# A change to a kernel

A Trainium2 kernel in raw Bass. Each change is traced through the code before it is run; then its result is given, and at the end why.

## The inputs

From the reference program:

~~~python
D_MODEL = 2048
BATCH = 1
SEQ = 256
DEPTH = 1
CONV_CH = 1024
CONV_K = 31
N_HEADS = 8
QK_NOPE = 128
QK_ROPE = 64
V_HEAD = 128
QK_HEAD = QK_NOPE + QK_ROPE
Q_LORA = 768
KV_LORA = 512
ATTN_CH = N_HEADS * V_HEAD
MIX_WIDTH = CONV_CH + ATTN_CH
IN_COLS = 2 * CONV_CH + Q_LORA + KV_LORA + QK_ROPE
ROPE_THETA = 10000.0
Q_BLOCK = 128
D_FF = ((8 * D_MODEL // 3 + 255) // 256) * 256
EPS = 1e-6
POOL_WIDTH = D_MODEL // 2
POOL_WINDOWS = (2, 4, 8, 16)
POOL_GROUP = POOL_WIDTH // len(POOL_WINDOWS)
LRU_WIDTH = D_MODEL // 2
LRU_HEADS = 8
LRU_HEAD_DIM = LRU_WIDTH // LRU_HEADS
CONV_WIDTH = 4
LRU_C = 8.0
MIX_WIDTH_2 = POOL_WIDTH + LRU_WIDTH
IN_PROJ_WIDTH = POOL_WIDTH + 2 * LRU_WIDTH
PEER_HEADS = 8
PEER_N_KEYS = 128
PEER_N_EXPERTS = PEER_N_KEYS * PEER_N_KEYS
PEER_D_KEY = 256
PEER_HALF = PEER_D_KEY // 2
PEER_TOPK = 16
PEER_CHUNK = 128
_drawn_inputs = setup_inputs
def setup_inputs(seed=0):
    out = dict(first_inputs(seed))
    for name, value in second_inputs(seed + 1).items():
        if name != "x":
            out[name + "_2"] = value
    return out
def setup_inputs(seed=0):
    import zlib
    import numpy as np
    out = dict(_drawn_inputs(seed))
    spreads = {}
    factors = {'conv_ln_b': 3.154,
     'norm1_g_2': 3.928,
     'pool_b_2': 7.617,
     'pool_scale_2': 18.987,
     'conv_b_2': 12.506,
     'gate_a_b_2': 64.0,
     'gate_x_b_2': 50.406,
     'norm2_g_2': 30.272,
     'norm_f_g_2': 7.851}
    for name, (base, spread) in spreads.items():
        noise = np.random.default_rng([zlib.crc32(name.encode()), seed]).standard_normal(out[name].shape)
        drawn = base * np.exp(spread * noise) if base else spread * noise
        out[name] = __import__('jax').numpy.asarray(drawn.astype(out[name].dtype))
    for name, factor in factors.items():
        out[name] = (out[name] * factor).astype(out[name].dtype)
    return out
~~~

## The kernel

This version passes the check below. Parts that the changes do not touch are left out, as marked.

~~~python
from contextlib import ExitStack
import numpy as np
import concourse.bass as bass
from concourse import mybir
ALU = mybir.AluOpType
ACT = mybir.ActivationFunctionType
AX = mybir.AxisListType
F32 = mybir.dt.float32
F32R = mybir.dt.float32r
I32 = mybir.dt.int32
U32 = mybir.dt.uint32
P = 128
S = 256
TT = S // P
D = 2048
DT = D // P
# ... lines 17 to 34 left out
PH = 8
# ... lines 36 to 59 left out
ROWS_AT = {0: range(2), 2: range(2, 4), 8: range(4, 6), 20: range(6, 7), 24: range(7, 9), 31: range(9, 11), 37: range(11, 13),
           43: range(13, ROWS_ALL)}
ROWS_FREE = {2: 1, 8: 2, 20: 4, 24: 5, 31: 6, 37: 7, 43: PH}
def row_buffers():
    before, uses, count, plan = {}, {}, {}, []
    ring, base = [], 0
    for j, what in enumerate(ROW_ORDER):
        if j in ROWS_AT:
            turn = (j - base) % len(ring) if ring else 0
            ring, base = [*ROWS_AT[j], *ring[turn:], *ring[:turn]], j
        b = ring[(j - base) % len(ring)]
# ... lines 71 to 74 left out
        before[b] = (user, count[user])
    return plan
ROW_PLAN = row_buffers()
RING = 4
UNIT = 2048
KU = 8
# ... lines 81 to 83 left out
def unit_plan():
# ... lines 85 to 91 left out
    for name, n, split in seq:
        unit[name], piece[name], plain[name] = len(free), n_piece, n_plain
        for _ in range(n):
            loads.append({"uq": 4}.get(name, 1) + (loads[-RING] if len(loads) >= RING else 0))
# ... lines 96 to 111 left out
PARAM_TILES = (
    (("pre_mix_norm", 16), ("q_norm", 6), ("kv_norm", 4), ("conv_b", 8), ("conv_ln_g", 8), ("conv_ln_b", 8),
# ... lines 114 to 119 left out
def param_columns():
    at, col = {}, 0
    for tile in PARAM_TILES:
        for name, rows in tile:
            at[name] = col
            col += rows
    return at, col
def build(nc, A, out):
    PC, NPARAM = param_columns()
    with ExitStack() as ctx:
# ... lines 130 to 134 left out
        for name, words in (("raw", RING * UNIT), ("whi", 4 * 1024), ("wlo", 4 * 1024), ("xhi", DT * S), ("xlo", DT * S),
                            ("res", DT * S), ("tmp", DT * S), ("mix", DT * S), ("arena", 10240), ("rest", 4736), ("spare", 960)):
# ... lines 137 to 140 left out
        raw = sb("raw", "raw", 0, [P, RING, UNIT])
        whi = sb("whi", "whi", 0, [P, 4, KU, P], F32R)
        wlo = sb("wlo", "wlo", 0, [P, 4, KU, P], F32R)
        x_split = sb("x_split", "xhi", 0, [P, DT, 2, S], F32R)
        xhi, xlo = x_split[:, :, 0, :], x_split[:, :, 1, :]
        res = sb("res", "res", 0, [P, DT, S])
        tmp = sb("tmp", "tmp", 0, [P, DT, S])
        mix = sb("mix", "mix", 0, [P, DT, S])
# ... lines 149 to 174 left out
        conv_a = sb("conv_a", "arena", 0, [P, CT, S])
        conv_u = sb("conv_u", "arena", 2048, [P, CT, CPAD + S])
        q_lat = sb("q_lat", "arena", 4336, [P, QLT, S])
        kv_lat = sb("kv_lat", "arena", 5872, [P, KVT, S])
        k_raw = sb("k_raw", "arena", 6896, [P, S])
        sig = sb("sig", "arena", 7152, [P, 2, 2, S])
        sq_ln = sb("sq_ln", "arena", 2048, [P, CT, S])
        rot = sb("rot", "arena", 7152, [P, HEADS // 2, S])
        mean_b = sb("mean_b", "arena", 8176, [P, S])
        angle = sb("angle", "arena", 8432, [P, S])
        cosT = sb("cosT", "arena", 8688, [P, S])
        sinT = sb("sinT", "arena", 8944, [P, S])
        k_pe = sb("k_pe", "arena", 9200, [P, S])
        q_nope = sb("q_nope", "wlo", 2048, [P, HEADS, S])
        q_pe = sb("q_pe", "whi", 3072, [P, HEADS // 2, S])
        k_nope = sb("k_nope", "xlo", 0, [P, HEADS, S])
        v_tok = sb("v_tok", "xlo", 2048, [P, TT, HEADS * VH])
        h_split = sb("h_split", "arena", 0, [P, HCH, 2, S], F32R)
        hhi, hlo = h_split[:, :, 0, :], h_split[:, :, 1, :]
        silu = sb("silu", "arena", 2 * HCH * S, [P, 2, S])
        hid = sb("hid", "arena", 2 * HCH * S + 2 * S, [P, 2, S])
        LPAD = LCONV - 1
        p_u = sb("p_u", "arena", 0, [P, 8, WMAX + S])
        l_x = sb("l_x", "arena", 2176, [P, 8, LPAD + S])
        l_i = sb("l_i", "arena", 2176, [P, 8, S])
        l_gelu = sb("l_gelu", "arena", 4248, [P, 8, S])
        l_xc = sb("l_xc", "arena", 6296, [P, 8, S])
        win = sb("win", "arena", 8344, [P, WMAX + S])
        win2 = sb("win2", "arena", 8616, [P, WMAX + S])
        edge = sb("edge", "arena", 8888, [P, len(POOL_WINDOWS), WMAX])
        p_d = tmp[:, 0:8, :]
        l_m = tmp[:, 8:16, :]
        l_r = mix[:, 8:16, :]
        acc = sb("acc", "arena", 0, [P, TT, D])
# ... lines 209 to 222 stand in the diff
        work = sb("work", "spare", 0, [P, 2, NKEY])
        cand = sb("cand", "spare", 256, [P, TOPK * TOPK])
        cand2 = sb("cand2", "spare", 512, [P, TOPK * TOPK])
        top_v = sb("top_v", "spare", 768, [P, 2, TOPK])
        top_i = sb("top_i", "spare", 800, [P, 2, TOPK], U32)
        top_f = sb("top_f", "spare", 832, [P, 2, TOPK])
        ctop = sb("ctop", "spare", 864, [P, TOPK])
        cpos = sb("cpos", "spare", 880, [P, TOPK], U32)
        cposi = sb("cposi", "spare", 896, [P, 2, TOPK], I32)
        cposf = sb("cposf", "spare", 928, [P, 2, TOPK])
        pl_all = ctx.enter_context(nc.psum_tensor("pl", [P, 2048], F32))
        pg_all = ctx.enter_context(nc.psum_tensor("pg", [P, 2048], F32))
        pl = [pl_all[:, n * 512:(n + 1) * 512] for n in range(4)]
        pg = [pg_all[:, n * 512:(n + 1) * 512] for n in range(4)]
        def parts(pair):
            v = pl_all[:, pair * 1024:(pair + 1) * 1024].rearrange("p (f h s) -> p f h s", f=2, h=2)
            return v[:, :, 0, :], v[:, :, 1, :]
        z_tok = pg_all
        pnorm = pg[3][:, 0:S]
        x_in = [sem(f"x_in{c}") for c in range(4)]
        x_gain = sem("x_gain")
        x_pairs = sem("x_pairs")
        freq_read = sem("freq_read")
        par_in = sem("par_in")
        pos_in = sem("pos_in")
        slot_full = [sem(f"slot_full{n}") for n in range(RING)]
        w_hi = sem("w_hi")
# ... lines 250 to 296 left out
        z_scaled = sem("z_scaled")
# ... lines 298 to 323 left out
        out2_ready = sem("out2_ready")
        out2_added = sem("out2_added")
# ... lines 326 to 369 left out
        def col(name, t=0, n=1):
            return par[:, PC[name] + t:PC[name] + t + n]
        def conv_tap(k, c):
            return col("conv_w_lo", k * CT + c) if k < 16 else col("conv_w_hi", (k - 16) * CT + c)
        def plain(unit, *shape):
            n = int(np.prod(shape))
            v = raw[:, unit % RING, 0:n]
# ... lines 377 to 385 left out
        def _(sp):
            for c in range(4):
                sp.dma_start(res[:, 4 * c:4 * c + 4, :], A["x"][:, 4 * c:4 * c + 4, :]).then_inc(x_in[c], 16)
            sp.dma_start(par[:], A["par"]).then_inc(par_in, 16)
            def slot_free(unit, i=None, step=0):
                if unit < RING:
                    return
                split, count = FREE[unit - RING]
                s = w_lo if split else plain_used
                if i is None:
                    sp.wait_ge(s, count)
                else:
                    sp.wait_ge(s, i * step + (count - step))
            def split_unit(unit, src, k=KU):
                dst = raw[:, unit % RING, 0:k * CG].rearrange("p (k c) -> p k c", k=k)
                sp.dma_start(dst, src).then_inc(slot_full[unit % RING], 16)
            def block_of(w, k0, k, cols, c=CG):
                return w[0, k0 * P:(k0 + k) * P, cols:cols + c].rearrange("(k p) c -> p k c", p=P)
            def group(unit, w, cols):
                for half in range(2):
                    slot_free(unit + half)
                    split_unit(unit + half, block_of(w, half * KU, KU, cols))
            def groups(unit, n, parts, halves_first=False):
                for m in range(4):
                    j, half = (m % 2, m // 2) if halves_first else (m // 2, m % 2)
                    w, cols, step, k0, k = parts[j]
                    slot_free(unit + m)
                    split_unit(unit + m, block_of(w, k0 + half * k, k, cols), k)
                with sp.Fori(1, n) as i:
                    for j, (w, cols, step, k0, k) in enumerate(parts):
                        for half in range(2):
                            u = unit + 2 * j + half
                            slot_free(u + RING, i, 8)
                            src = w[0, (k0 + half * k) * P:(k0 + (half + 1) * k) * P, bass.ds(i * step + cols, CG)]
                            split_unit(u, src.rearrange("(k p) c -> p k c", p=P), k)
            for u in range(UNIT0["kraw"] + 1):
                slot_free(u)
                sp.dma_start(raw[:, u % RING, :], A["w_in"][u]).then_inc(slot_full[u % RING], 16)
                if u == 3:
                    sp.dma_start(angle[:].bitcast(I32), A["positions"].broadcast_to([P, S])).then_inc(pos_in, 16)
            for n in range(HEADS // 2):
                u = UNIT0["ukv"] + n
                c = 2 * (NOPE + VH)
                slot_free(u)
                sp.dma_start(plain(u, KVT, c), block_of(A["w_ukv"], 0, KVT, n * c, c)).then_inc(slot_full[u % RING], 16)
            for m in range(HEADS):
                u, n, half = UNIT0["uq"] + m, m // 2, m % 2
                slot_free(u)
                w = plain(u, QLT // 2, 2 * QK)
                for a in range(2):
                    for at, c, m in ((a * NOPE, 0, NOPE), (2 * NOPE + a * ROPE, NOPE, ROPE)):
                        src = block_of(A["w_uq"], half * QLT // 2, QLT // 2, (2 * n + a) * QK + c, m)
                        sp.dma_start(w[:, :, at:at + m], src).then_inc(slot_full[u % RING], 16)
            groups(UNIT0["out1"], 4, [(A["w_out"], j * CG, 2 * CG, 0, KU) for j in range(2)], True)
            for j, (t0, n) in enumerate(CHUNKS):
                groups(UNIT0[f"gu{j}"], n // 2, [(A[w], t0 * P, CG, 0, KU) for w in ("w_gate", "w_up")], j == 0)
                groups(UNIT0[f"down{j}"], 4, [(A["w_down"], a * CG, 2 * CG, t0, n // 2) for a in range(2)])
            for m in range(4):
                u = UNIT0["in2a"] + m
                slot_free(u)
                split_unit(u, block_of(A["w_in_2"], m // 2 * KU, KU, IN2_COLS[m % 2]))
            for n in range(2, 8):
                group(UNIT0["in2a"] + 2 * n, A["w_in_2"], IN2_COLS[n])
            for n, w in enumerate(("gate_a_w_2", "gate_x_w_2")):
                u = UNIT0["gates"] + n
                slot_free(u)
                sp.dma_start(plain(u, 8, P), A[w][0].rearrange("h p c -> p h c")).then_inc(slot_full[u % RING], 16)
            for n in range(8, 12):
                if n == 11:
                    u = UNIT0["pool"]
                    slot_free(u)
                    sp.dma_start(plain(u, 4, 2, 2 * P), A["pool_w_2"][0].rearrange("g (k p) c -> p g k c", p=P))\
                        .then_inc(slot_full[u % RING], 16)
                group(in2_unit(n), A["w_in_2"], IN2_COLS[n])
            groups(UNIT0["out2"], 4, [(A["w_out_2"], j * CG, 2 * CG, 0, KU) for j in range(2)])
            sp.wait_ge(lru_y, 8)
# ... lines 462 to 470 stand in the diff
                    sp.wait_ge(wq_used, 3)
                sp.dma_start(wq[m][:].rearrange("p k f c -> p (k f c)"), A["peer_wq_2"][m]).then_inc(wq_in[m], 16)
            sp.wait_ge(z_ready, TT)
            sp.dma_start(gain_d[0:1, :], A["norm_f_g_2"].rearrange("(a n) -> a n", a=1)).then_inc(gain_in, 16)
            for t in range(TT):
                for q in range(4):
                    sp.wait_ge(fin_out, 4 * t + q + 1)
                    sp.dma_start(out[0, t * P:(t + 1) * P, q * 512:(q + 1) * 512], acc[:, t, q * 512:(q + 1) * 512])\
                        .then_inc(stored, 16)
            sp.wait_ge(stored, 4 * 16 * TT)
        @block.gpsimd
        def _(pool):
            steps = [0]
            def link(ins):
                steps[0] += 1
                ins.then_inc(const_step, 1)
                pool.wait_ge(const_step, steps[0])
            nc.gpsimd.memset(ones[:], 1.0).then_inc(const_ready, 1)
            link(nc.gpsimd.memset(ident[:], 0.0))
            nc.gpsimd.affine_select(out=ident[:], in_=ident[:], compare_op=ALU.not_equal, fill=1.0, base=0,
                                    pattern=[[-1, P]], channel_multiplier=1).then_inc(const_ready, 1)
            HR = ROPE // 2
            link(nc.gpsimd.memset(rotT[:], 0.0))
            for c in range(0, P, HR):
                second = c // HR % 2
                cols = rotT[:, c:c + HR]
                last = nc.gpsimd.affine_select(out=cols, in_=cols, compare_op=ALU.not_equal, fill=1.0 if second else -1.0,
                                               base=HR - c if second else -HR - c, pattern=[[-1, HR]], channel_multiplier=1)
# ... lines 499 to 512 left out
            for m, name in enumerate(ADDED):
                sq = {"post": mix, "postf": mix}.get(name)
# ... lines 515 to 550 left out
        def _(pe):
# ... lines 552 to 562 left out
            def wide_total(name):
# ... lines 564 to 568 left out
                last = sq_r[:, 1] if name == "n2" else mix[:, 14:16, :]
# ... lines 570 to 572 left out
            def squares(name, g):
# ... lines 574 to 577 left out
                mm(pnorm, ones[:], tmp[:, 2 * g, :], start=(g == 0), stop=False)
                last = mm(pnorm, ones[:], tmp[:, 2 * g + 1, :], start=False, stop=(g == 7))
                if g == 7:
                    last.then_inc(norm_sum, 1)
            def half_group(first, half, banks, xs=x_split, k=KU, i=None, step=0, arriving=None, step_of=4, apart=True, between=None):
                for f in range(2):
# ... lines 584 to 587 left out
                    for t in range(k):
                        w, x = whi[:, n % 4, t, :], half * k + t
# ... lines 590 to 599 left out
                    for t in range(k):
                        last = mm(banks[f][:, 0:S], wlo[:, n % 4, t, :], xs[:, half * k + t, 0, :], start=False,
# ... lines 602 to 609 left out
            def two_groups(piece, arriving, name, apart=True):
                for x in range(KU):
                    if x % 2 == 0:
                        pe.wait_ge(x_lo, SPLITS[arriving] + x // 2 + 1)
                    for q in range(4):
# ... lines 615 to 617 left out
                        w = whi[:, n % 4, x, :]
# ... lines 619 to 627 left out
                for q in range(4):
                    n = piece + q
                    pe.wait_ge(w_lo, n + 1)
                    for x in range(KU):
                        last = mm(pl[q][:, 0:S], wlo[:, n % 4, x, :], x_split[:, x, 0, :], start=False, stop=False,
# ... lines 633 to 644 left out
            for t in range(12):
# ... lines 646 to 649 left out
                last = mm(pnorm, ones[:], tmp[:, t if t < 10 else t + 2, :], start=(t == 0), stop=(t == 11))
# ... lines 651 to 657 left out
            norm_total(NI["kv"], tmp[:, 6:10, :])
# ... lines 659 to 661 left out
            pe.wait_ge(slot_full[u % RING], landed(u))
            pe.wait_ge(in1_ready, 14)
            for t in range(DT):
                last = mm(pl[2][:, 0:S], plain(u, DT, 2 * ROPE)[:, t, :], mix[:, t, :], start=(t == 0), stop=(t == DT - 1))
            last.then_inc(plain_used, 1)
            norm_total(NI["q"], tmp)
            def keys_values(n):
                u = UNIT0["ukv"] + n
                pe.wait_ge(slot_full[u % RING], landed(u))
# ... lines 671 to 681 left out
            def head_queries(n, half):
                u = UNIT0["uq"] + 2 * n + half
                pe.wait_ge(slot_full[u % RING], landed(u))
# ... lines 685 to 734 left out
            prob = tmp[:, 8:12, :].rearrange("p a b -> p (a b)")
            probT = tmp[:, 12:16, :].rearrange("p a b -> p (a b)")
# ... lines 737 to 810 left out
            for n in range(2):
                u = UNIT0["gates"] + n
                pe.wait_ge(slot_full[u % RING], landed(u))
# ... lines 814 to 819 left out
                              start=True, stop=True)
                last.then_inc(gates_done, 1)
            pe.wait_ge(gates_done, 8)
            pe.sem_inc(plain_used, 2)
            layer(PIECE0["in2b"], 1, in2_ready, 8, apart=False)
            pe.wait_ge(in2_ready, 11)
            group(PIECE0["in2b"] + 8, PAIRS[0], apart=False)
            u = UNIT0["pool"]
            pe.wait_ge(slot_full[u % RING], landed(u))
            pe.wait_ge(gates_ready, 16)
            w = plain(u, 4, 2, 2 * P)
            for g in range(4):
                pe.wait_ge(pool_d, 2 * (g + 1))
                if g >= 3:
                    pe.wait_ge(pool_y, 2 * (g - 2))
                for f in range(2):
                    for k in range(2):
                        last = mm(pg[g % 3][:, f * S:(f + 1) * S], w[:, g, k, f * P:(f + 1) * P], p_d[:, 2 * g + k, :],
                                  start=(k == 0), stop=(k == 1))
                last.then_inc(pool_done, 1)
            pe.wait_ge(pool_done, 4)
            pe.sem_inc(plain_used, 1)
            pe.wait_ge(in2_ready, 12)
            group(PIECE0["in2b"] + 12, PAIRS[1], apart=False)
            pe.wait_ge(out2_ready, 1)
            half_group(PIECE0["out2"], 0, PAIRS[0], arriving="out2")
            half_group(PIECE0["out2"] + 2, 1, PAIRS[0], arriving="out2")
            pe.wait_ge(out2_ready, 2)
# ... lines 848 to 854 stand in the diff
                    if half == 0 and tokens[0] == 0:
                        pe.wait_ge(wq_ready, n + 1)
                    w = wq[2 * n + half]
                    pe.wait_ge(wq_in[2 * n + half], 32 if n else 16)
                    for t in range(KU):
                        for f in range(2):
                            first = half == 0 and t == 0 and f == 0 and tokens[0] == 0
                            last = mm(bank[:, f * S + cols:f * S + cols + width], w[:, t, f, :],
                                      mix[:, half * KU + t, cols:cols + width], start=first,
                                      stop=(half == 1 and t == KU - 1), skip_group_check=True)
                    if half == 1:
                        last.then_inc(done, 1)
            def peer_scores(n, tokens=range(TT)):
                if n == 0 and tokens[0] == 0:
                    pe.wait_ge(q0_ready, 1)
                else:
                    pe.wait_ge(wq_ready, n + 3)
                if n >= 2:
                    pe.wait_ge(sc_ready, 2 * (n - 1))
                for t in tokens:
                    for half in range(2):
                        m = 2 * t + half
                        last = mm(pl[2 + n % 2][:, m * P:(m + 1) * P], qh[:, n % 2, half, t * P:(t + 1) * P],
                                  keysT[:, half * PH + n, :], start=True, stop=True)
                last.then_inc(sc_done, 1)
            def token_rows(t):
                pe.wait_ge(norm_inv, NI["n2"] + 1)
                for m in range(4 * t, 4 * t + 4):
                    f4 = m % 4
                    if m == 4:
                        pe.wait_ge(rstd_tok, 1)
                    elif m == 5:
                        pe.wait_ge(sc_ready, 1)
                    elif m >= 6:
                        pe.wait_ge(tok_r, m - 1)
                    bank = pg[f4] if t == 0 else pl[3 - m % 2]
                    for f in range(4):
                        last = nc.tensor.transpose(bank[:, f * P:(f + 1) * P],
# ... lines 893 to 898 stand in the diff
            for t in range(TT):
                last = nc.tensor.transpose(pl[3][:, t * P:(t + 1) * P], rstd[:, t * P:(t + 1) * P], ident[:])
            last.then_inc(rstd_T, 1)
            token_rows(0)
            token_rows(1)
            queries(0, tokens=(1,))
            queries(1)
            pe.wait_ge(tok_r, 8)
            peer_scores(0, (1,))
            peer_scores(1)
            for n in range(2, PH):
                queries(n)
                if n > 2:
                    peer_scores(n - 1)
            peer_scores(PH - 1)
            def add_row(t, n, k):
                b, use, at, _ = ROW_PLAN[ROW_AT["v", t, n, k]]
                pe.wait_ge(diag_ready, at)
                pe.wait_ge(row_full[b], 16 * use)
                final = t == 1 and (n, k) == (PH - 1, TOPK - 1)
                before_final = t == 1 and (n, k) == (PH - 1, TOPK - 3)
                for q in (0, 1, 2) if final else (3, 0, 1, 2):
                    last = mm(pl[q], diag[:, (at - 1) % 4, :], row[b][:, q * 512:(q + 1) * 512],
                              start=(t == 1 and n == 0 and k == 0),
                              stop=(final or t == 0 and (n, k) == (PH - 1, TOPK - 1) or before_final and q == 3),
                              skip_group_check=True)
                    if final or before_final and q == 3:
                        last.then_inc(last_added, 1)
# ... lines 927 to 948 left out
        def _(act):
            activation = nc.scalar.activation
            def copy(o, i):
                return nc.scalar.activation(o, i, ACT.Copy)
# ... lines 953 to 966 left out
            def weights_hi(unit, piece, k=KU, i=None, step=0, halves=(0, 1), after=None, parts=(0, 1)):
                for half in halves:
                    u = unit + half
                    act.wait_ge(slot_full[u % RING], landed(u) if i is None else i * (2 * step) + landed(u))
                    w = raw[:, u % RING, 0:k * CG].rearrange("p (k f c) -> p k f c", k=k, f=2)
                    for f in parts:
                        n = piece + 2 * half + f
                        if after:
                            act.wait_ge(hi_used, after)
                        elif n >= 4:
                            act.wait_ge(piece_used, n - 3 if i is None else i * step + (n - 3))
                        copy(whi[:, n % 4, 0:k, :], w[:, :, f, :]).then_inc(w_hi, 1)
            def input_hi(ready, gain, unit, piece, after):
                def square(t):
                    activation(tmp[:, t:t + 2, :], res[:, t:t + 2, :], ACT.Square).then_inc(norm_sq, 1)
                for t in range(0, DT, 2):
                    if t >= 12:
                        weights_hi(unit, piece, halves=(0,), after=after, parts=(t // 2 - 6,))
                    act.wait_ge(ready, t // 2 + 1)
                    activation(xhi[:, t, :], res[:, t, :], ACT.Copy, scale=col(gain, t))
                    activation(xhi[:, t + 1, :], res[:, t + 1, :], ACT.Copy, scale=col(gain, t + 1)).then_inc(x_hi, 1)
                    if t < 12:
                        square(t)
                weights_hi(unit, piece, halves=(1,), after=after, parts=(0,))
                square(12)
                square(14)
                weights_hi(unit, piece, halves=(1,), after=after, parts=(1,))
            for c in range(4):
# ... lines 995 to 1000 stand in the diff
                act.wait_ge(norm_out, t + 2)
                copy(xhi[:, t:t + 2, :], mix[:, t:t + 2, :]).then_inc(x_hi, 1)
                if t == 6:
                    weights_hi(UNIT0["in1"], PIECE0["in1"], halves=(0,), parts=(1,))
            weights_hi(UNIT0["in1"], PIECE0["in1"], halves=(1,))
            def in1_out(g):
                act.wait_ge(piece_used, PIECE0["in1"] + 4 * (g + 1))
                a, b = PAIRS[g % 2]
                if g < 8:
                    j = g // 2
                    if g % 2 == 0:
                        dst, fn = conv_a[:, 2 * j:2 * j + 2, :], ACT.Copy
                    else:
                        dst, fn = sig[:, j % 2], ACT.Sigmoid
                        if j >= 2:
                            act.wait_ge(u_ready, j - 1)
                else:
                    j = g - 8
                    dst, fn = (kv_lat[:, 2 * j:2 * j + 2, :] if j < 2 else q_lat[:, 2 * j - 4:2 * j - 2, :]), ACT.Copy
                activation(dst[:, 0, :], a[:, 0:S], fn)
                activation(dst[:, 1, :], b[:, 0:S], fn).then_inc(in1_ready, 1)
            PAIRS = (pl[0:2], pl[2:4])
            for g in range(1, len(IN1_COLS)):
                weights_hi(UNIT0["in1"] + 2 * g, PIECE0["in1"] + 4 * g)
                in1_out(g - 1)
                if g == 2:
                    act.wait_ge(freq_done, 1)
                    copy(small[:, 32:33], pg[0][:, 0:1]).then_inc(freq_read, 1)
                if g == 10:
                    act.wait_ge(in1_ready, 12)
                    norm_squares(NI["kv"], kv_lat, tmp[:, 6:10, :])
                if g == 11:
# ... lines 1033 to 1035 left out
                    activation(cosT[:], cosT[:], ACT.Sin, bias=halfpi[:], scale=-1.0).then_inc(trig_ready, 1)
# ... lines 1037 to 1039 left out
            norm_squares(NI["q"], q_lat, tmp)
# ... lines 1041 to 1058 left out
            score = tmp[:, 0:4, :].rearrange("p a b -> p (a b)")
            prob = tmp[:, 8:12, :].rearrange("p a b -> p (a b)")
            probT = tmp[:, 12:16, :].rearrange("p a b -> p (a b)")
# ... lines 1062 to 1076 left out
            def outputs(hd):
                act.wait_ge(o_done, hd + 1)
                copy(mix[:, 8 + hd, :], pg[1 + hd % 2][:, 0:S]).then_inc(o_ready, 1)
            def conv_out(tiles):
                for c in tiles:
                    activation(mix[:, c, :], conv_a[:, c, :], ACT.Silu, bias=col("conv_ln_b", c)).then_inc(conv_silu, 1)
            def out1_hi(t):
                copy(xhi[:, t:t + 2, :], mix[:, t:t + 2, :]).then_inc(x_hi, 1)
# ... lines 1085 to 1098 left out
            norm_squares(NI["conv"], mix, conv_a)
# ... lines 1100 to 1105 left out
            activation(sq_ln[:, 0:4, :], mix[:, 8:12, :], ACT.Square).then_inc(norm_sq, 1)
# ... lines 1107 to 1125 left out
            activation(sq_ln[:, 4:8, :], mix[:, 12:16, :], ACT.Square).then_inc(norm_sq, 1)
            weights_hi(u + 2, pc + 4, halves=(0,))
            norm_root(NI["attn"])
            for t in range(8, DT, 2):
# ... lines 1130 to 1132 left out
            def gains(a, name, norm, g, i=None):
                done = sq_count(NI[norm], g)
                act.wait_ge(norm_sq, done if i is None else i * 2 + done)
                for f in range(2):
                    t = 2 * g + f
                    if i is None:
                        d, gain = a[:, t, :], col(name, t)
# ... lines 1140 to 1142 left out
                    last = activation(d, d, ACT.Copy, scale=gain)
# ... lines 1144 to 1161 left out
            layer("out1", 4, out1_copied, out1_ready, tmp, mix, lambda: weights_hi(UNIT0["gu0"], PIECE0["gu0"], halves=(0,)))
# ... lines 1163 to 1166 left out
            for c, (t0, n) in enumerate(CHUNKS):
# ... lines 1168 to 1192 left out
                def down_squares(g, i=None):
# ... lines 1194 to 1196 left out
                    activation(two_tiles(mix, g, i), two_tiles(tmp, g, i), ACT.Square).then_inc(norm_sq, 1)
                    gains(tmp, "post_ffn_norm", "postf", g, i)
# ... lines 1199 to 1212 left out
            activation(small[:, 0:8], small[:, 0:8], ACT.Exp, scale=-1.0).then_inc(lam_exp, 1)
# ... lines 1214 to 1223 left out
            for hd in range(8):
# ... lines 1225 to 1227 left out
                activation(l_r[:, hd, :], pg[hd % 3][:, 0:S], ACT.Sigmoid, bias=col("gate_a_b_2", hd)).then_inc(gates_ready, 1)
                activation(l_i[:, hd, :], pg[hd % 3][:, S:2 * S], ACT.Sigmoid, bias=col("gate_x_b_2", hd)).then_inc(gates_ready, 1)
# ... lines 1230 to 1233 left out
            for hd in range(8):
                activation(l_m[:, hd, :], l_r[:, hd, :], ACT.Tanh, scale=small[:, 16 + hd:17 + hd]).then_inc(decay, 1)
            act.wait_ge(decay, 8)
            for hd in range(8):
                activation(l_r[:, hd, :], l_r[:, hd, :], ACT.Exp, scale=small[:, 8 + hd:9 + hd]).then_inc(decay, 1)
# ... lines 1239 to 1247 left out
            for t in range(0, DT, 4):
                act.wait_ge(*((pool_y, t + 4) if t < 8 else (lru_y, t - 4)))
                copy(xhi[:, t:t + 4, :], mix[:, t:t + 4, :]).then_inc(x_hi, 1)
# ... lines 1251 to 1253 left out
            def query_squares(g, i=None):
                act.wait_ge(z_scaled, g + 1 if i is None else i * 2 + (g + 1))
# ... lines 1256 to 1258 left out
                activation(sq_r[:, g % 2], two_tiles(res, g, i), ACT.Square).then_inc(norm_sq, 1)
# ... lines 1260 to 1285 left out
            def gate_exp(t, n):
                act.wait_ge(sel_max, t * PH + n + 1)
                at = t * HROWS + n * TOPK
                g = gate[:, at:at + TOPK]
                activation(g, g, ACT.Exp, scale=small[:, 56 + t:57 + t]).then_inc(sel_exp, 1)
            def gelu_dots(pair):
                act.wait_ge(dot_done, (pair + 1) * 2 * TOPK)
                d = dots[:, pair * 2 * TOPK:(pair + 1) * 2 * TOPK]
                activation(d, d, ACT.Gelu_apprx_tanh).then_inc(act_ready, 1)
            def weight_matrix(t, n, k):
                at = ROW_PLAN[ROW_AT["v", t, n, k]][2]
                if k <= 1:
                    act.wait_ge(weight_ready, t * PH // 2 + n // 2 + 1)
                if at > 4:
                    act.wait_ge(row_added, at - 4)
                c = t * HROWS + n * TOPK + k
                activation(diag[:, (at - 1) % 4, :], ident[:], ACT.Copy, scale=dots[:, c:c + 1]).then_inc(diag_ready, 1)
            def final_root(t):
                act.wait_ge(fin_inv, t + 1)
                activation(small[:, 36 + t:37 + t], small[:, 34 + t:35 + t], ACT.Sqrt).then_inc(fin_rstd, 1)
            query_copy(0, (0,), q0_done, q0_ready)
            score_copy(0, (0,))
            act.wait_ge(rstd_T, 1)
            copy(small[:, 56:56 + TT], pl[3][:, 0:TT * P].rearrange("p (t c) -> p t c", t=TT)[:, :, 0]).then_inc(rstd_tok, 1)
            for m in range(8):
                act.wait_ge(tok_T, m + 1)
                t, f4 = m // 4, m % 4
                copy(acc[:, t, f4 * 512:(f4 + 1) * 512], pg[f4] if t == 0 else pl[3 - m % 2]).then_inc(tok_r, 1)
            query_copy(0, (1,))
            query_copy(1)
            score_copy(0, (1,))
            score_copy(1)
            query_copy(2)
            for n in range(3, PH):
                query_copy(n)
# ... lines 1321 to 1335 stand in the diff
                t, n = divmod(i - LAG, PH)
# ... lines 1337 to 1343 stand in the diff
            for m, q in enumerate((3, 0, 1, 2)):
                act.wait_ge(y_ready, m + 2)
                activation(pl[q], acc[:, 1, q * 512:(q + 1) * 512], ACT.Square, accum_out=small[:, 40 + q:41 + q])\
                    .then_inc(fin_sq, 1)
            final_root(1)
        @block.vector
        def _(dve):
            V = nc.vector
            steps = [0]
            def link(ins):
                steps[0] += 1
                ins.then_inc(dve_step, 1)
                dve.wait_ge(dve_step, steps[0])
            def norm_inverse(n, d):
                dve.wait_ge(norm_sum, n + 1)
                link(V.tensor_scalar(meansq[:], pnorm, 1.0 / d, EPS, ALU.mult, ALU.add))
                if n:
                    dve.wait_ge(norm_rstd, n)
                V.reciprocal(invms[:], meansq[:]).then_inc(norm_inv, 1)
            def norm_scale(n, d):
                norm_inverse(n, d)
                dve.wait_ge(norm_rstd, n + 1)
            def norm_finish(n, src, gain, dst, d):
                norm_scale(n, d)
                for t in range(NORMS[n][1]):
                    V.scalar_tensor_tensor(dst[:, t, :], src[:, t, :], col(gain, t), rstd[:], ALU.mult, ALU.mult)\
                        .then_inc(norm_out, 1)
            def weights_lo(unit, piece, k=KU, i=None, step=0, between=None, halves=(0, 1), early=False, parts=(0, 1)):
                for half in halves:
                    u = unit + half
                    w = raw[:, u % RING, 0:k * CG].rearrange("p (k f c) -> p k f c", k=k, f=2)
                    for f in parts:
                        n = piece + 2 * half + f
                        dve.wait_ge(w_hi, n + 1 if i is None else i * step + (n + 1))
                        if early:
                            dve.wait_ge(piece_used, n - 3)
                        V.tensor_tensor(wlo[:, n % 4, 0:k, :], w[:, :, f, :], whi[:, n % 4, 0:k, :].bitcast(F32), ALU.subtract)\
                            .then_inc(w_lo, 1)
                        if between:
                            between()
            def input_lo(name, src, tiles=range(0, DT, 4)):
                for t in tiles:
                    dve.wait_ge(x_hi, SPLITS[name] + t // 4 + 1)
                    V.tensor_tensor(xlo[:, t:t + 4, :], src[:, t:t + 4, :], xhi[:, t:t + 4, :].bitcast(F32), ALU.subtract)\
                        .then_inc(x_lo, 1)
            TURN = 2 * np.pi
            T1 = 6.28125
            T2 = float(np.float32(np.round((TURN - T1) * 2.0 ** 21) / 2.0 ** 21))
            T3 = float(np.float32(TURN - T1 - T2))
            MAGIC = 1.5 * 2.0 ** 23
            a_ = angle[:]
            s_ = sinT[:]
            c_ = cosT[:]
            for s, n in ((out2_ready, 2), (wq_ready, 2), (in2_ready, 2), (down_ready, 2), (in1_ready, 2), (out1_ready, 2),
                         (gate_scaled, 1), (mul_ready, 1), (hid_lo, 1)):
                dve.sem_inc(s, n)
            V.memset(conv_u[:, :, 0:CPAD], 0.0)
            for c in (2, 3):
                dve.wait_ge(norm_sq, c + 1)
# ... lines 1403 to 1415 stand in the diff
                        .then_inc(norm_out, 2)
                if t:
                    f = slice(t - 2, t)
                    dve.wait_ge(x_hi, SPLITS["in1"] + t // 2)
                    V.tensor_tensor(xlo[:, f, :], mix[:, f, :], xhi[:, f, :].bitcast(F32), ALU.subtract).then_inc(x_lo, 1)
                if t in (8, 12):
                    weights_lo(UNIT0["in1"], PIECE0["in1"], halves=(0,), parts=(t // 4 - 2,))
            weights_lo(UNIT0["in1"], PIECE0["in1"], halves=(1,))
            taps = []
            n_taps = [0]
            def add_taps(n):
                for k, c in taps[n_taps[0]:n_taps[0] + n]:
                    u = conv_u[:, c, k:k + S]
                    if k == 0:
                        ins = V.tensor_scalar(conv_a[:, c, :], u, conv_tap(0, c), col("conv_b", c), ALU.mult, ALU.add)
                    else:
                        dve.wait_ge(conv_step, n_taps[0] - 1)
                        ins = V.scalar_tensor_tensor(conv_a[:, c, :], u, conv_tap(k, c), conv_a[:, c, :], ALU.mult, ALU.add)
                    ins.then_inc(conv_step, 1)
                    n_taps[0] += 1
            def trig():
                dve.wait_ge(pos_in, 16)
                dve.wait_ge(freq_read, 1)
                link(V.tensor_copy(c_, a_.bitcast(I32)))
                link(V.tensor_scalar(a_, c_, small[:, 32:33], None, ALU.mult))
                link(V.tensor_scalar(s_, a_, 1.0 / TURN, None, ALU.mult))
                link(V.tensor_scalar(s_, s_, MAGIC, None, ALU.add))
                link(V.tensor_scalar(s_, s_, MAGIC, None, ALU.subtract))
# ... lines 1444 to 1481 left out
            score = tmp[:, 0:4, :].rearrange("p a b -> p (a b)")
            prob = tmp[:, 8:12, :].rearrange("p a b -> p (a b)")
# ... lines 1484 to 1507 left out
            def finish(n, src, gain):
                dve.wait_ge(norm_rstd, n + 1)
                for t in range(CT):
                    V.scalar_tensor_tensor(src[:, t, :], src[:, t, :], col(gain, t), rstd[:], ALU.mult, ALU.mult).then_inc(norm_out, 1)
            def out1_lo(t):
                dve.wait_ge(x_hi, SPLITS["out1"] + t // 2 + 1)
                V.tensor_tensor(xlo[:, t:t + 2, :], mix[:, t:t + 2, :], xhi[:, t:t + 2, :].bitcast(F32), ALU.subtract)\
# ... lines 1515 to 1532 left out
            finish(NI["conv"], mix, "conv_out_norm")
# ... lines 1534 to 1547 left out
            for t in range(8, DT + 2, 2):
                if t < DT:
                    for f in (t, t + 1):
                        V.scalar_tensor_tensor(mix[:, f, :], mix[:, f, :], col("attn_out_norm", f - 8), rstd[:], ALU.mult, ALU.mult)\
# ... lines 1552 to 1571 left out
            def residual(n, ready, next_gain, name, unit, piece, turn):
                dve.wait_ge(gained, 8 * turn)
                norm_scale(n, D)
                for k in range(9):
                    if k < 8:
                        f = slice(2 * k, 2 * k + 2)
                        V.tensor_tensor(tmp[:, f, :], tmp[:, f, :], rstd[:].unsqueeze(1).broadcast_to([P, 2, S]), ALU.mult)\
                            .then_inc(norm_out, 2)
                        dve.wait_ge(norm_out, tiles_before(n) + 2 * k + 2)
                        V.tensor_tensor(res[:, f, :], res[:, f, :], tmp[:, f, :], ALU.add).then_inc(ready, 1)
                    if k == 8:
                        weights_lo(unit + 2, piece + 4, halves=(0,), early=True, parts=(0,))
                    if k:
                        dve.wait_ge(x_hi, SPLITS[name] + k)
                        for t in (2 * k - 2, 2 * k - 1):
                            last = V.scalar_tensor_tensor(xlo[:, t, :], res[:, t, :], col(next_gain, t), xhi[:, t, :].bitcast(F32),
# ... lines 1588 to 1591 left out
            layer("out1", 4, out1_copied, out1_ready, tmp)
# ... lines 1593 to 1595 left out
            for c, (t0, n) in enumerate(CHUNKS):
# ... lines 1597 to 1628 left out
                if c == 0:
                    norm_scale(NI["ffn"], D)
# ... lines 1631 to 1641 left out
                def down_out(g, i=None):
                    dve.wait_ge(piece_used, pd + 4 * (g + 1) if i is None else i * 8 + (pd + 4 * (g + 1)))
                    d = two_tiles(tmp, g, i)
# ... lines 1645 to 1662 left out
            lam = col("lru_lambda_2", 0, 8)
# ... lines 1664 to 1681 left out
            norm_scale(NI["n1"], D)
# ... lines 1683 to 1699 left out
            def short_conv(c):
                dve.wait_ge(in2_ready, 2 + c // 2 + 1)
                for k in range(LCONV):
                    src, wk = l_x[:, c, k:k + S], col("conv_w_2", k * 8 + c)
                    if k == 0:
                        ins = V.tensor_scalar(l_xc[:, c, :], src, wk, col("conv_b_2", c), ALU.mult, ALU.add)
# ... lines 1706 to 1746 left out
            for g in range(4):
                dve.wait_ge(pool_done, g + 1)
                for f in range(2):
                    t = 2 * g + f
                    V.tensor_scalar(mix[:, t, :], pg[g % 3][:, f * S:(f + 1) * S], col("pool_b_2", t), col("pool_scale_2", t),
# ... lines 1752 to 1756 left out
            for q in range(2):
                input_lo("out2", mix, (4 * q,))
                for hd in range(4 * q, 4 * q + 4):
                    if hd % 2 == 0:
                        dve.wait_ge(gelu_ready, hd // 2 + 1)
                    V.tensor_tensor(mix[:, 8 + hd, :], l_xc[:, hd, :], l_gelu[:, hd, :], ALU.mult).then_inc(lru_y, 1)
            input_lo("out2", mix, (8, 12))
# ... lines 1764 to 1766 left out
            def out2_out(g, i=None):
                dve.wait_ge(piece_used, pc + 4 * (g + 1) if i is None else i * 8 + (pc + 4 * (g + 1)))
                r = two_tiles(res, g, i)
# ... lines 1770 to 1776 left out
                V.tensor_tensor(two_tiles(mix, g, i), two_tiles(res, g, i), gains.unsqueeze(2).broadcast_to([P, 2, S]), ALU.mult)\
                    .then_inc(z_scaled, 1)
# ... lines 1779 to 1786 left out
            norm_scale(NI["n2"], D)
# ... lines 1788 to 1859 left out
            def final_scale(t):
                link(V.tensor_scalar(small[:, 34 + t:35 + t], small[:, 32 + t:33 + t], 1.0 / D, EPS, ALU.mult, ALU.add))
# ... lines 1862 to 1947 left out
def laid_out(inputs):
# ... lines 1949 to 1951 left out
    a["x"] = a["x"][0].T.reshape(DT, P, S).transpose(1, 0, 2)
# ... lines 1953 to 1955 left out
    units = [block(w, half * KU, KU, c, CG).reshape(P, UNIT) for c in IN1_COLS for half in range(2)]
    k = block(w, 0, DT, 2 * CONV_CH + (QLT + KVT) * P, ROPE)
    units.append(np.concatenate([k, k], 2).reshape(P, UNIT))
    a["w_in"] = np.stack(units)
    w = a["peer_wq_2"][0]
    a["peer_wq_2"] = np.stack([block(w, m % 2 * KU, KU, m // 2 * CG, CG).reshape(P, UNIT) for m in range(2 * PH)])
    a["peer_keys_2"] = np.concatenate([a[name][0].transpose(2, 0, 1) for name in ("peer_keys1_2", "peer_keys2_2")], 1)
    return a
def kernel(**inputs):
# ... lines 1965 to 1973 left out
    out = nc.dram_tensor("out", (1, S, D), F32, kind="ExternalOutput").ap()
# ... lines 1975 to 1977 left out
~~~

## The check

Each version is built for the chip and then run in the instruction-level simulator with its race detector on. The run must end, and the outputs must be finite and agree with the reference within bounds. A version can fail by a data race, a semaphore race, a deadlock, NaN or inf, wrong values, a read of memory that it has not written, or a refusal by the build. The simulator fills memory that was never written with NaN and refuses most reads of bytes that still belong to an earlier tile.

## Change 1, to the kernel above

~~~diff
--- before.py
+++ after.py
@@ -209,14 +209,14 @@
         keysT = sb("keysT", "tmp", 0, [P, 2 * PH, NKEY])
         gain_d = sb("gain_d", "arena", TT * D + 2 * PH * NKEY, [P, D])
         W0 = UNIT0["out2"] + 16
-        homes = [("res", 0), ("res", D)] + [("raw", (W0 + m) % RING * UNIT) for m in range(4)]
-        homes += [("whi", 0), ("whi", D), ("wlo", 0), ("xlo", 0), ("xlo", D), ("wlo", D), ("tmp", D)]
-        homes += [("arena", 2 * D), ("arena", 4 * D), ("mix", 0), ("mix", D)]
+        ring = [("raw", (W0 + m) % RING * UNIT) for m in range(4)]
+        homes = [("res", 0), ("res", D), ("tmp", D), ("arena", 2 * D), ("arena", 4 * D), ring[0]]
+        homes += [("whi", 0), ("whi", D), ("wlo", 0), ("xlo", 0), ("xlo", D), ("wlo", D), ring[1]]
+        homes += [ring[2], ring[3], ("mix", 0), ("mix", D)]
         row = [sb(f"row{n}", region, start, [P, D]) for n, (region, start) in enumerate(homes)]
         diag = sb("diag", "rest", sq_sum_at, [P, 4, P])
-        wq_homes = [("raw", (W0 + m) % RING * UNIT) for m in range(4)]
-        wq_homes += [("tmp", D), ("arena", 2 * D), ("arena", 4 * D), ("whi", 0), ("whi", D), ("wlo", 0)]
-        wq_homes += [("xlo", 0), ("xlo", D), ("wlo", D), *wq_homes[4:7]]
+        wq_homes = [("tmp", D), ("arena", 2 * D), ("arena", 4 * D), *ring, ("whi", 0), ("whi", D), ("wlo", 0)]
+        wq_homes += [("xlo", 0), ("xlo", D), ("wlo", D), *ring[1:]]
         wq = [sb(f"wq{m}", region, start, [P, KU, 2, P]) for m, (region, start) in enumerate(wq_homes)]
         qh = sq_r
         sc = [sb(f"sc{t}", "xhi", t * 2 * PH * NKEY, [P, PH, 2, NKEY]) for t in range(TT)]
@@ -462,9 +462,9 @@
             sp.dma_start(gain_d[:], A["norm2_g_2"].broadcast_to([P, D])).then_inc(zgain_in, 16)
             sp.wait_ge(pool_done, 4)
             sp.dma_start(keysT[:], A["peer_keys_2"]).then_inc(keys_in, 16)
-            for m in (4, 5, 6, 0, 1, 2, 3, 7, 8, 9, 10, 11, 12, 13, 14):
-                if m < 4:
-                    slot_free(W0 + m)
+            for m in range(15):
+                if 3 <= m < 7:
+                    slot_free(W0 + m - 3)
                 elif m == 7:
                     sp.wait_ge(piece_used, PIECE0["out2"] + 32)
                 elif m >= 13:
@@ -848,7 +848,7 @@
             group(PIECE0["out2"] + 4, PAIRS[1])
             layer(PIECE0["out2"], 4, out2_ready, first=1)
             pe.wait_ge(keys_in, 16)
-            pe.wait_ge(z_scaled, 8)
+            pe.wait_ge(z_scaled, 4)
             def queries(n, halves=(0, 1), tokens=range(TT), done=wq_used):
                 bank, cols, width = pl[n % 2], tokens[0] * P, len(tokens) * P
                 for half in halves:
@@ -893,6 +893,7 @@
                                                    res[:, f4 * 4 + f, t * P:(t + 1) * P], ident[:])
                     last.then_inc(tok_T, 1)
             queries(0, (0,), (0,), q0_done)
+            pe.wait_ge(z_scaled, 8)
             wide_total("n2")
             queries(0, (1,), (0,), q0_done)
             peer_scores(0, (0,))
@@ -995,6 +996,8 @@
                 act.wait_ge(x_in[c], 16)
                 activation(tmp[:, 4 * c:4 * c + 4, :], res[:, 4 * c:4 * c + 4, :], ACT.Square).then_inc(norm_sq, 1)
             act.wait_ge(par_in, 16)
+            for f in range(8, DT):
+                activation(mix[:, f, :], res[:, f, :], ACT.Copy, scale=col("pre_mix_norm", f)).then_inc(x_gain, 1)
             weights_hi(UNIT0["in1"], PIECE0["in1"], halves=(0,), parts=(0,))
             norm_root(NI["x"])
             for t in range(0, DT, 2):
@@ -1321,15 +1324,19 @@
                 if n == 3:
                     late_query_weights(15)
                 score_copy(n - 1)
+                if n == 5:
+                    gate_exp(0, 0)
+                    gate_exp(0, 1)
+                if n == 6:
+                    gelu_dots(0)
             score_copy(PH - 1)
-            gate_exp(0, 0)
             for i in range(2 * PH + LAG):
                 if i == PH + LAG:
                     act.wait_ge(row_added, HROWS)
                     copy(acc[:, 0, :], pl_all[:]).then_inc(y_ready, 1)
                     act.wait_ge(y_ready, 1)
                     activation(pl_all[:], acc[:, 0, :], ACT.Square, accum_out=small[:, 32:33]).then_inc(fin_sq, 1)
-                if i % 2 == 0 and 2 <= i <= 2 * PH:
+                if i % 2 == 0 and 4 <= i <= 2 * PH:
                     gelu_dots(i // 2 - 1)
                 if i == 2 * PH:
                     activation(small[:, 60:61], halfpi[:], ACT.Sqrt)
@@ -1337,7 +1344,7 @@
                 for k in range(TOPK):
                     if i >= LAG and row_user("v", t, n, k) == "add":
                         weight_matrix(t, n, k)
-                    if k == 9 and i + 1 < 2 * PH:
+                    if k == 9 and 2 <= i + 1 < 2 * PH:
                         gate_exp(*divmod(i + 1, PH))
                     if k == 7 and i == PH + LAG:
                         final_root(0)
@@ -1403,13 +1410,13 @@
                 a = 4 * c
                 V.tensor_tensor(tmp[:, a:a + 2, :], tmp[:, a:a + 2, :], tmp[:, a + 2:a + 4, :], ALU.add).then_inc(x_pairs, 1)
             dve.wait_ge(par_in, 16)
-            for c in range(4):
+            for c in range(2):
                 f = slice(4 * c, 4 * c + 4)
                 dve.wait_ge(x_in[c], 16)
                 V.tensor_tensor(mix[:, f, :], res[:, f, :], col("pre_mix_norm", 4 * c, 4).unsqueeze(2).broadcast_to([P, 4, S]), ALU.mult)\
                     .then_inc(x_gain, 1)
             norm_scale(NI["x"], D)
-            dve.wait_ge(x_gain, 4)
+            dve.wait_ge(x_gain, 10)
             for t in range(0, DT + 2, 2):
                 if t < DT:
                     V.tensor_tensor(mix[:, t:t + 2, :], mix[:, t:t + 2, :], rstd[:].unsqueeze(1).broadcast_to([P, 2, S]), ALU.mult)\
~~~

### Trace

1. Hunks in the diff's order.
   - Hunk 1 permutes `homes` (17 row buffers) and `wq_homes` (16 weight blocks) over res, tmp, arena, raw, whi, wlo, xlo and mix.
   - Hunk 2 loads `wq[m]` for m = 0..14 in order, with `slot_free(W0 + m - 3)` for m = 3..6.
   - Hunk 3 lowers PE's wait before the queries from `z_scaled` 8 to 4.
   - Hunk 4 puts `z_scaled` 8 after the first half of query 0. That half writes `pl[0]` and reads `mix` tiles 0..7 and `wq[0]`.
   - Hunk 5 lets ScalarE write `mix` tiles 8..15 with 8 increments of `x_gain`.
   - Hunks 6 and 7 move `gate_exp(0,0)`, `gate_exp(0,1)` and `gelu_dots(0)` into ScalarE's query loop.
   - Hunk 8 cuts VectorE's gain loop to c = 0, 1 and waits for `x_gain` 10.

2. Hunk 1, weights. The new list is 0 tmp D, 1 arena 2D, 2 arena 4D, 3..6 ring 0..3, 7 whi 0, 8 whi D, 9 wlo 0, 10 xlo 0, 11 xlo D, 12 wlo D, 13..15 ring 1..3. Which blocks share bytes? 13 with 4, 14 with 5, 15 with 6, the same index pairs as before. Blocks 4 and 5 belong to query 2, so `sp.wait_ge(wq_used, 3)` for m = 13 and 14 still covers them. Block 15 goes through `late_query_weights(15)`, whose body is left out. Its predecessor index 6 is unchanged.

3. Hunk 2. Index 3 is ring 0, the raw slot `W0 % RING`, and it waits `slot_free(W0)`. Index 6 is ring 3 and waits `slot_free(W0 + 3)`. Each wait matches its slot. The physical load order (tmp D, two arena pieces, four raw slots, then whi) is what it was, and m = 7 still takes the `piece_used` wait. This hunk is consistent.

4. Hunk 1, rows, against `ROWS_AT` and `ROWS_FREE`.
   - Rows 2, 3 (j = 2, value 1) are tmp D and arena 2D, that is wq 0, 1 of query 0.
   - Rows 4, 5 (value 2) are arena 4D and ring 0, wq 2, 3 of query 1.
   - Row 6 (value 4) is whi 0, wq 7 of query 3.
   - Rows 7, 8 (value 5) are wq 8, 9; rows 9, 10 (value 6) are wq 10, 11.
   - Rows 11, 12 (value 7) are wlo D and ring 1, wq 12 and 13 of query 6.
   - Rows 13, 14 (value 8) are ring 2, 3, wq 14, 15; rows 15, 16 are mix.
   Every last reader fits its count. Arena 2D covers words 4096..6143, `gain_d` 6144..8191 and arena 4D 8192..10239, so none overlap and `acc` stays below 4096. The permutation closes.

5. Hunks 3 and 4, operand side. Does half 0 of query 0 read unwritten `mix`? It reads `mix[:, half * KU + t, cols:cols + width]` with half = 0, t = 0..7 and columns 0..127. VectorE's `out2_out(g)` writes tiles 2g and 2g+1 and increments `z_scaled` once. A count of 4 therefore covers g = 0..3, tiles 0..7. Half 1 and `wide_total("n2")` come after `z_scaled` 8. The SBUF operand is ordered.

6. Output side. What protects `pl[0]`? `queries(0, (0,), (0,), q0_done)` takes `bank = pl[n % 2]` = `pl[0]` and writes columns 0..127 and 256..383, the first matmul with `start=first`. The output projection has eight groups alternating `PAIRS[0]` and `PAIRS[1]`: group 0 on `PAIRS[0]`, group 1 on `PAIRS[1]`, then `layer(PIECE0["out2"], 4, out2_ready, first=1)`. With `(pl[0:2], pl[2:4])` as ScalarE prints the pairs, groups 0, 2, 4, 6 land in `pl[0]` and `pl[1]`. The helper `parts(pair)` also covers `pl_all`, both column halves of each bank. Group 6 is thus the last tenant of `pl[0]`, emptied by VectorE in `out2_out(6)`.

7. Which wait orders `out2_out(6)` before the new write? The candidates in turn:
   - `z_scaled` 4 is met when `out2_out(3)` ends. Group 6's evacuation gives count 7.
   - `out2_ready` starts at 2 through `dve.sem_inc`. The printed first waits are 1 and 2, so group 7 would wait for 8, which is 2 + 6, the end of `out2_out(5)`. That frees `pl[2:4]` and leaves group 6 uncovered.
   - `pe.wait_ge(wq_ready, n + 1)` wants 1, while VectorE adds 2 to `wq_ready` at the start. It is met at once.
   - `wq_in[0]` at 16 follows a DMA into tmp D, queued after `lru_y` 8, `pool_done` 4 and the gain and key loads. Before the change block 0 sat in a raw slot behind `slot_free(W0)`; that tie is gone too. `keys_in` follows `pool_done` only.
   None of them names the evacuation of group 6.

8. Could group 7's own operands carry the order? PE waits on `w_lo` for pieces 28..31, made by VectorE. Piece 31 needs `w_hi`, which needs `piece_used` 28, the count `out2_out(6)` waits for. Only if VectorE issued `out2_out(6)` before its last `weights_lo` of group 7 would that wait cover it. The VectorE loop (lines 1779 to 1786) is left out. ScalarE's printed loop runs `weights_hi(...)` of group g and then `in1_out(g - 1)`. The printed lines give no order here.

9. Consequence. PE may start query 0 in `pl[0]` while VectorE's read of group 6 is unordered with it. The Trainium skill's PSUM page says two engines on one bank and quadrant at once raise a collision, reads included, so they must be guarded by semaphore. If the write came first, `res` tile 12 would also take wrong values. The old `z_scaled` 8 was the wait that closed this.

10. Hunks 5 and 8. ScalarE has passed `x_in[0..3]` and `par_in` when it writes `mix` tiles 8..15. It adds 8 and VectorE adds 2, so `x_gain` 10 means all sixteen tiles. Activation Copy with a `[P,1]` scale is legal on ScalarE. No fault shows.

11. Hunks 6 and 7, counts. `gate_exp` now runs for (0,0) and (0,1) at n = 5; the loop resumes at i + 1 = 2, so each runs once. `gelu_dots(0)` runs at n = 6 and the loop starts at i = 4 with pair 1, also once each. Could n = 6 stall for ever? It waits `dot_done` 32 before `query_copy(7)`. By then `wq_used` 7 has been reached, which frees all rows before j = 43. VectorE's selection order is left out, so a cycle is neither shown nor ruled out.

12. Weighing. The re-homing, the gain split and the moved activations agree with their counts. The lowered `z_scaled` wait removes the only printed guard on `pl[0]`, and the detector needs no bad timing to report an unordered pair. A deadlock from the early `gelu_dots` ranks far behind. The forecast is a data race on `pl[0]` between PE's first query matmuls and VectorE's evacuation of output group 6, with the hidden VectorE order as the remaining doubt.

Verdict before the run: it fails with a data race (chance of passing: 30 in 100).

### Result

The version failed with a data race.

~~~text
PsumBankConflict: PSUM bank conflict (core 0): PE WRITE(pl) and the earlier DVE READ(pl) both use PSUM bank 0, partitions 0-31, and nothing orders them: the earlier instruction is DVE instruction #1369 and engine PE is only synchronized with DVE instructions through #1367.
Prior Instruction I-13133 : DVE TensorTensor wait:S[out2_added]>=R[DVE_tmp_13130] out=[dt.float32@res_53_set:R[DVE_tmp_13128][[4096, 128], [1, 512]]] in=[dt.float32@res_53_set:R[DVE_tmp_13128][[4096, 128], [1, 512]], dt.float32@pl_set+256:[[2048, 128], [512, 2], [1, 256]]] op=AluOpType.add  update:S[out2_ready]++1
Current Instruction I-6818 :  PE Matmult wait:S[wq_in00]>=16 out=[dt.float32@pl_set:[[2048, 128], [1, 128]]] in=[dt.float32@mix_55_set:[[4096, 128], [1, 128]], dt.float32@wq0_122_set:[[2048, 128], [1, 128]]] start_tensor_calc=True stop_tensor_calc=False tile_size=(128, 128) tile_position=(0, 0) 
~~~

## Trying a fix

Steps 6 to 9 found this. PE's `Matmult` at `wq_in00` 16 writes bank 0. Unordered DVE #1369 reads `pl_set+256` and increments `out2_ready`, likely in `out2_out(6)`; PE is synchronized only through #1367. `z_scaled` 4 stops at group 3; count 7 covers group 6.

~~~diff
--- before.py
+++ after.py
@@ -849,5 +849,5 @@
             layer(PIECE0["out2"], 4, out2_ready, first=1)
             pe.wait_ge(keys_in, 16)
-            pe.wait_ge(z_scaled, 4)
+            pe.wait_ge(z_scaled, 7)
             def queries(n, halves=(0, 1), tokens=range(TT), done=wq_used):
                 bank, cols, width = pl[n % 2], tokens[0] * P, len(tokens) * P
~~~

Each output group adds one to `z_scaled`, from an instruction that reads the `res` tiles the evacuation wrote, so 7 follows group 6's last read of `pl[0]` and still covers `mix` tiles 0 to 7. Group 7 uses the other banks, and `z_scaled` 8 stays before the second half. No new cycle arises, since 8 is awaited soon after. The remaining risk is a hidden fault, chiefly the early `gelu_dots(0)` against the left-out selection order. Chance of passing: 83 in 100.

The patched version passed the check.

The run confirms that a count of 7 orders the reported pair; the patched version was not run on a chip. The patch cures the fault and keeps the early first half of query 0, though that half now waits for three more groups' `z_scaled` increments than with 4. That group 7 uses the other banks rests on the left-out `layer`, and that the seventh `z_scaled` increment follows group 6's last read of `pl[0]` rests partly on the left-out lines of `out2_out`. No run tested the other hunks alone, so they are not proven singly.

## Why change 1 failed

The waits before a matmul must together cover the last reader on another engine of the PSUM bank it writes, as well as the writers of its operands. Before the change `pe.wait_ge(z_scaled, 8)` covered both the last reader of `pl[0]` and the writer of `mix` for query 0's first matmuls.

On a chip the PSUM skill page says that a TensorE write and a VectorE read on one bank and quadrant at the same time raise `PSUM_COLLISION` and return wrong data. Whether the two overlap in time there is not run.

The trace in hindsight. The forecast was right. Steps 6 and 7 decided it, and they hold.

Two details are loose: in step 7 `keys_in` follows `lru_y` 8 as well as `pool_done` 4, and in step 1 `wq_homes` is not a pure permutation, since its three repeated homes change from tmp and arena to ring 1..3. Step 8 left the VectorE loop open, and the result settles its doubt: the weights did not give PE the order it needed. Step 7's values for the later `out2_ready` waits rest on left-out lines. Step 11's possible stall at `gelu_dots(0)` is settled for the simulator, since the patched version keeps that call and ends.

To carry over. When a wait is lowered to let a matmul start early, check the PSUM bank it writes as well as the operands it reads: the new count, or another wait before the matmul, must still cover the last evacuation of that bank by another engine.
